# A change to a kernel

A Trainium2 kernel in Tile for eight cores. Each change is traced through the code before it is run; then its result is given, and at the end why.

## The inputs

From the reference program:

~~~python
D_MODEL = 2048
BATCH = 1
SEQ = 256
DEPTH = 1
N_META = 16
BLOCK = 128
PAD = BLOCK - N_META
ATT_WIDTH = D_MODEL // 2
ATT_HEAD_DIM = 64
ATT_Q_HEADS = ATT_WIDTH // ATT_HEAD_DIM
ATT_KV_HEADS = 2
ATT_GROUP = ATT_Q_HEADS // ATT_KV_HEADS
ATT_KV_WIDTH = ATT_KV_HEADS * ATT_HEAD_DIM
WINDOW = 128
ROPE_THETA = 10000.0
RET_WIDTH = D_MODEL - ATT_WIDTH
RET_HEAD_DIM = 256
RET_HEADS = RET_WIDTH // RET_HEAD_DIM
MIX_WIDTH = ATT_WIDTH + RET_WIDTH
SPLITS = [ATT_WIDTH,
          ATT_WIDTH + ATT_KV_WIDTH,
          ATT_WIDTH + 2 * ATT_KV_WIDTH,
          ATT_WIDTH + 2 * ATT_KV_WIDTH + RET_WIDTH,
          ATT_WIDTH + 2 * ATT_KV_WIDTH + 2 * RET_WIDTH,
          ATT_WIDTH + 2 * ATT_KV_WIDTH + 3 * RET_WIDTH]
IN_COLS = ATT_WIDTH + 2 * ATT_KV_WIDTH + 4 * RET_WIDTH
PEER_HEADS = 8
PEER_N_KEYS = 128
PEER_N_EXPERTS = PEER_N_KEYS * PEER_N_KEYS
PEER_D_KEY = 256
PEER_HALF = PEER_D_KEY // 2
PEER_TOPK = 16
PEER_TOKEN_BLOCK = 128
LN_EPS = 1e-5
def setup_float32(seed: int = 0) -> dict:
    key = jax.random.key(0)
    ks = jax.random.split(key, 16)
    nrm = lambda k, shape: jax.random.normal(k, shape, jnp.float32)
    x = nrm(ks[0], (BATCH, SEQ, D_MODEL))
    meta_tokens = nrm(ks[1], (N_META, D_MODEL))
    ln_in_g = 1.0 + 0.02 * nrm(ks[2], (D_MODEL,))
    ln_in_b = 0.02 * nrm(ks[3], (D_MODEL,))
    beta = DEEPNORM_BETA
    col_scale = jnp.concatenate([
        jnp.ones((ATT_WIDTH + ATT_KV_WIDTH,), jnp.float32),
        jnp.full((ATT_KV_WIDTH,), beta, jnp.float32),
        jnp.ones((2 * RET_WIDTH,), jnp.float32),
        jnp.full((RET_WIDTH,), beta, jnp.float32),
        jnp.ones((RET_WIDTH,), jnp.float32)])
    w_in = nrm(ks[4], (DEPTH, D_MODEL, IN_COLS)) * (D_MODEL ** -0.5) * col_scale
    att_sinks = 0.5 * nrm(ks[5], (DEPTH, ATT_Q_HEADS))
    w_out = nrm(ks[6], (DEPTH, MIX_WIDTH, D_MODEL)) * (MIX_WIDTH ** -0.5) * beta
    ln_mix_g = 1.0 + 0.02 * nrm(ks[7], (DEPTH, D_MODEL))
    ln_mix_b = 0.02 * nrm(ks[8], (DEPTH, D_MODEL))
    peer_wq = nrm(ks[9], (DEPTH, D_MODEL, PEER_HEADS * PEER_D_KEY)) * (D_MODEL ** -0.5)
    peer_subkeys = nrm(ks[10], (DEPTH, PEER_HEADS, 2, PEER_N_KEYS, PEER_HALF)) * (PEER_HALF ** -0.5)
    peer_u = nrm(ks[11], (DEPTH, PEER_N_EXPERTS, D_MODEL)) * (D_MODEL ** -0.5)
    peer_v = nrm(ks[12], (DEPTH, PEER_N_EXPERTS, D_MODEL)) * beta
    ln_ffn_g = 1.0 + 0.02 * nrm(ks[13], (DEPTH, D_MODEL))
    ln_ffn_b = 0.02 * nrm(ks[14], (DEPTH, D_MODEL))
    return {"x": x, "meta_tokens": meta_tokens, "ln_in_g": ln_in_g, "ln_in_b": ln_in_b,
            "w_in": w_in, "att_sinks": att_sinks, "w_out": w_out,
            "ln_mix_g": ln_mix_g, "ln_mix_b": ln_mix_b,
            "peer_wq": peer_wq, "peer_subkeys": peer_subkeys, "peer_u": peer_u, "peer_v": peer_v,
            "ln_ffn_g": ln_ffn_g, "ln_ffn_b": ln_ffn_b}
def setup_float32(seed=0):
    import zlib
    import numpy as np
    out = dict(_drawn_inputs(seed))
    spreads = {}
    factors = {'att_sinks': 8.0, 'ln_ffn_g': 2.779, 'ln_ffn_b': 2.788}
    for name, (base, spread) in spreads.items():
        noise = np.random.default_rng([zlib.crc32(name.encode()), seed]).standard_normal(out[name].shape)
        drawn = base * np.exp(spread * noise) if base else spread * noise
        out[name] = __import__('jax').numpy.asarray(drawn.astype(out[name].dtype))
    for name, factor in factors.items():
        out[name] = (out[name] * factor).astype(out[name].dtype)
    return out
def setup_inputs():
    return {k: jnp.asarray(v).astype(jnp.bfloat16) for k, v in setup_float32(0).items()}
~~~

## The kernel

This version passes the check below. Parts that the changes do not touch are left out, as marked.

~~~python
import ml_dtypes
import numpy as np
import concourse.bass as bass
import concourse.tile as tile
from concourse import mybir
BF = mybir.dt.bfloat16
F32 = mybir.dt.float32
F16 = mybir.dt.float16
U32 = mybir.dt.uint32
A = mybir.AluOpType
AF = mybir.ActivationFunctionType
AX = mybir.AxisListType
GROUPS = [list(range(8))]
ALL = ("core_a", "core_b", "hbm")
ALPHA = 2.0 ** 0.25
EPS = 1e-5
def input_shard_spec():
    return {
        "att_sinks": (None, ALL),
        "peer_wq": (None, None, ALL),
        "peer_subkeys": (None, ALL, None, None, None),
        "peer_u": (None, ALL, None),
        "peer_v": (None, ALL, None),
    }
def _tables():
# ... lines 26 to 39 left out
    mask = np.full((128, 400), -1e30, np.float32)
    qp, kp = q[:, None] + 16, np.arange(144)[None, :]
    d = qp - kp
    mask[:, :144][(d >= 0) & (d < 128)] = 0.0
    qp, kp = q[:, None] + 144, np.arange(256)[None, :] + 16
    d = qp - kp
    mask[:, 144:][(d >= 0) & (d < 128)] = 0.0
# ... lines 47 to 59 left out
    def angles(dh, rows):
        inv = (10000.0 ** (-np.arange(0, dh, 2, dtype=np.float32) / np.float32(dh))).astype(np.float32)
        return (inv[rows][:, None] * pos[None, :]).astype(np.float32)
    aa = angles(64, np.arange(128) % 32)
    ar = angles(256, np.arange(128))
    cf = np.concatenate([np.cos(aa), np.sin(aa), np.cos(ar), np.sin(ar)], 1).astype(np.float16)
    dec = np.zeros((4, 128, 640), np.float32)
    for h in range(4):
        g = 1.0 - 2.0 ** (-5.0 - h)
        for col, (k0, kn, q0, qn) in zip((0, 256, 512), ((0, 16, 16, 256), (16, 128, 16, 256), (144, 128, 144, 128))):
            rel = (q0 + np.arange(qn))[None, :] - (k0 + np.arange(kn))[:, None]
            dec[h, :kn, col:col + qn] = np.where(rel >= 0, np.exp(np.maximum(rel, 0) * np.log(g)), 0.0) / 16.0
    pc = np.zeros((8, 128, 4), np.float32)
# ... lines 73 to 77 left out
def kernel(tc, ins, outs):
# ... lines 79 to 93 left out
    def vec(k):
        return ins[k][0] if len(ins[k].shape) == 2 else ins[k][:]
    p0_cm = tc.sbuf_pool(name="p0", bufs=1)
    p0 = p0_cm.__enter__()
    stage_cm = tc.tile_pool(name="stage", bufs=3, side="right")
    stage = stage_cm.__enter__()
# ... lines 100 to 102 left out
    pmm = mm_cm.__enter__()
# ... lines 104 to 107 left out
    def mm(shape, dtype=F32):
        return pmm.tile(shape, dtype, name="mm", tag="mm")
    def tr(shape, dtype=BF):
        return ptr.tile(shape, dtype, name="tr", tag="tr")
    def wide(name, tag):
        return p0.tile([128, 2048], BF, name=name, tag=tag)
# ... lines 114 to 116 left out
    E = mybir.EngineType
# ... lines 118 to 120 left out
    xm = early.tile([128, 256], BF, name="xm")
    adma = nc.scalar.dma_start
    dma(out=xm[:], in_=ins["meta_tokens"].rearrange("t (q f) -> (t q) f", q=8))
    for h in range(2):
        dma(out=xt[0][:, 1024 * h:1024 * h + 1024], in_=x[0:128, 1024 * h:1024 * h + 1024])
    blkf = p0.tile([128, 128], F32, name="blkf")
    adma(out=blkf[:], in_=blk_d[:, :])
    ident_t = p0.tile([128, 128], BF, name="ident")
    adma(out=ident_t[:], in_=id_d[:, :])
    gbrow = p0.tile([16, 2, 128], BF, name="gbrow")
    adma(out=gbrow[:, 0, :], in_=ins["ln_in_g"].rearrange("(c p) -> c p", p=128))
    adma(out=gbrow[:, 1, :], in_=ins["ln_in_b"].rearrange("(c p) -> c p", p=128))
    warm = p0.tile([128, 1], F32, name="warm")
    nc.vector.memset(warm[:], 0.0)
    nc.scalar.activation(warm[:], warm[:], AF.Exp)
    sink = p0.tile([128, 2], BF, name="sink")
    adma(out=sink[:], in_=ins["att_sinks"][:, :].to_broadcast([128, 2]))
    cb = p0.tile([128, cb_np.shape[1]], BF, name="cb")
    adma(out=cb[:, 0:128], in_=cb_d[:, 0:128])
    gv = p0.tile([8, 6, 256], BF, name="gv", tag="part0")
    for n, k in enumerate(("ln_in_g", "ln_in_b", "ln_mix_g", "ln_mix_b", "ln_ffn_g", "ln_ffn_b")):
        adma(out=gv[:, n, :], in_=vec(k).rearrange("(q f) -> q f", q=8))
    for h in range(2):
        dma(out=xt[1][:, 1024 * h:1024 * h + 1024], in_=x[128:256, 1024 * h:1024 * h + 1024])
    un = []
    NAT = 6
    def load_u():
        m = len(un)
        if m < NAT:
            t = stage.tile([128, 2048], BF, name="un")
            dma(out=t[:], in_=u[128 * m:128 * m + 128, :])
            un.append(t)
    wkv = early.tile([128, 16, 128], BF, name="wkv")
    waq = early.tile([128, 16, 128], BF, name="waq")
    wnat = early.tile([128, 16, 384], BF, name="wnat")
    wo = [early.tile([128, 2048], BF, name=f"wo{k}") for k in range(2)]
    wrk = p0.tile([128, 16, 256], BF, name="wrk", tag="big0")
    wrq = p0.tile([128, 16, 256], BF, name="wrq", tag="big1")
    dma(out=wkv[:, :, 0:64], in_=wr[:, :, bass.ds(kv * 64 + 1024, 64)])
    dma(out=wkv[:, :, 64:128], in_=wr[:, :, bass.ds(kv * 64 + 1152, 64)])
    dma(out=waq[:], in_=wr[:, :, bass.ds(pid * 128, 128)])
    ca = early.tile([128, ca_np.shape[1]], BF, name="ca")
    dma(out=ca[:], in_=ca_d[:, :])
    cf = early.tile([128, cf_np.shape[1]], F16, name="cf")
# ... lines 165 to 168 left out
    dec = early.tile([128, 640], F16, name="dec")
    dma(out=wnat[:, :, 0:256], in_=wr[:, :, bass.ds(hd * 256 + 3328, 256)])
    dma(out=dec[:], in_=dec_d[bass.ds(hd, 1), :, :].rearrange("a p f -> (a p) f"))
    pc = p0.tile([128, 4], F32, name="pc")
# ... lines 173 to 176 left out
    xo = [early.tile([128, 256], BF, name=f"xo{j}") for j in range(2)]
# ... lines 178 to 182 left out
    skr = p0.tile([128, 2, 128], BF, name="skr")
# ... lines 184 to 188 left out
    neghalf = p0.tile([128, 1], F32, name="neghalf")
    nc.vector.memset(neghalf[:], -0.5)
    ebase = p0.tile([128, 16], F32, name="ebase")
    nc.vector.memset(ebase[:], float(np.exp(np.float64(1.0))))
    def rsqrt_eps(var_ap, name):
        ve = p0.tile([128, 1], F32, name=f"ve_{name}")
        nc.vector.tensor_scalar(ve[:], var_ap, EPS, None, A.add)
        rs = p0.tile([128, 1], F32, name=f"rs_{name}")
        nc.gpsimd.tensor_tensor(rs[:], ve[:], neghalf[:], A.pow)
        return rs
    gbc = p0.tile([128, 2, 16], F32, name="gbc")
    hT = early.tile([128, 16, 272], BF, name="hT")
    class Norm:
        def __init__(self, t, name):
            self.t, self.name = t, name
            self.st = early.tile([128, 4, 6], F32, name=f"st_{name}")
            self.mv = early.tile([128, 2], F32, name=f"mv_{name}")
        def stats(self, ks):
            for k in ks:
                nc.vector.bn_stats(self.st[:, k, :], self.t[:, 512 * k:512 * k + 512])
        def rstd(self):
            nc.vector.bn_aggr(self.mv[:], self.st[:])
            self.rs = rsqrt_eps(self.mv[:, 1:2], self.name)
        def apply(self):
            for h in range(2):
                hs = slice(1024 * h, 1024 * h + 1024)
                nc.vector.tensor_scalar(self.t[:, hs], self.t[:, hs], self.mv[:, 0:1], self.rs[:], A.subtract, A.mult)
    class Own:
        def __init__(self, src, name):
            self.src, self.name = src, name
        def local(self):
            st = p0.tile([128, 6], F32, name=f"ost_{self.name}")
            mv = p0.tile([128, 2], F32, name=f"omv_{self.name}")
            nc.vector.bn_stats(st[:], self.src)
            nc.vector.bn_aggr(mv[:], st[:])
            nc.vector.scalar_tensor_tensor(mv[:, 1:2], mv[:, 0:1], mv[:, 0:1], mv[:, 1:2], A.mult, A.add)
            self.mv = mv
        def combine(self):
            self.ps = tr([128, 2], F32)
            nc.tensor.matmul(self.ps[:], lhsT=blkf[:], rhs=self.mv[:], start=True, stop=True)
        def rstd(self):
            m2 = p0.tile([128, 4], F32, name=f"om2_{self.name}")
            nc.vector.tensor_copy(m2[:, 0:2], self.ps[:])
            nc.vector.scalar_tensor_tensor(m2[:, 2:3], m2[:, 0:1], m2[:, 0:1], m2[:, 1:2], A.mult, A.subtract)
            nc.vector.tensor_scalar(m2[:, 3:4], m2[:, 2:3], -1.0, EPS, A.mult, A.add)
            rs = p0.tile([128, 1], F32, name=f"ors_{self.name}")
            nc.gpsimd.tensor_tensor(rs[:], m2[:, 3:4], neghalf[:], A.pow)
            self.mean, self.rs = m2[:, 0:1], rs
        def centre(self, tmp, n):
            nc.vector.scalar_tensor_tensor(tmp, self.src, self.mean, gb[:, n, :], A.subtract, A.mult)
        def scale(self, tmp, dst, n):
            nc.vector.scalar_tensor_tensor(dst, tmp, self.rs[:], gb[:, n + 1, :], A.mult, A.add)
    uT = []
    evac = [0]
    def transpose_u(engines):
        m = len(uT)
        ut = p0.tile([128, 16, 128], BF, name="ut", tag=f"ut{m}")
        uT.append(ut)
        for b in range(2):
            ps = putr.tile([128, 8, 128], BF, name="ups")
            for c in range(8):
                s = 1024 * b + 128 * c
                nc.tensor.transpose(ps[:, c, :], un[m][:, s:s + 128], ident)
            if engines[b] == "v":
                nc.vector.tensor_copy(ut[:, 8 * b:8 * b + 8, :], ps[:])
            else:
                nc.scalar.copy(ut[:, 8 * b:8 * b + 8, :], ps[:])
        load_u()
    def evac_h(dst, ps, c, eng):
        if eng == "a":
            nc.scalar.activation(dst, ps, AF.Identity, bias=gbc[:, 1, c:c + 1], scale=gbc[:, 0, c:c + 1])
        else:
            nc.vector.tensor_scalar(dst, ps, gbc[:, 0, c:c + 1], gbc[:, 1, c:c + 1], A.mult, A.add)
    cols = ((0, 144), (144, 128))
    spans = ((0, 16), (16, 128), (144, 128))
    kT = early.tile([128, 272], BF, name="kT")
    qT = early.tile([128, 256], BF, name="qT")
    rk = early.tile([128, 2, 272], BF, name="rk")
    rq = early.tile([128, 2, 256], BF, name="rq")
    av = [None] * 3
    rv = [early.tile([16 if k == 0 else 128, 256], BF, name=f"rv{k}") for k in range(3)]
    gate = [early.tile([128, 128], F32, name=f"gate{j}") for j in range(2)]
    sinkf = p0.tile([128, 4], F32, name="sinkf")
    mixT = [early.tile([128, 2, 128], BF, name=f"mixT{j}") for j in range(2)]
    gb = p0.tile([128, 6, 256], BF, name="gb")
    pre = [p0.tile([128, 256], F32, name=f"pre{j}") for j in range(2)]
    h1 = [p0.tile([128, 256], F32, name=f"h1_{j}") for j in range(2)]
    part = [None, None]
    recv = [None, None]
    def scratch(name):
        return early.tile([128, 144], F32, name=name, tag=name)
    class KV:
        def __init__(self, j):
            self.j = j
        def proj(self):
            t0, n = cols[self.j]
            ps = mm([128, 144])
            for c in range(16):
                nc.tensor.matmul(ps[:, :n], lhsT=wkv[:, c, :], rhs=hT[:, c, t0:t0 + n], start=c == 0, stop=c == 15)
            self.raw = early.tile([128, 144], BF, name=f"rawkv{self.j}")
            nc.scalar.copy(self.raw[:, :n], ps[:, :n])
        def turn(self):
            j, raw = self.j, self.raw
            t0, n = cols[j]
            self.ps2 = ps2 = mm([128, 2, 144])
            nc.tensor.matmul(ps2[:, 0, :n], lhsT=dupm, rhs=raw[:, :n], start=True, stop=True)
            nc.tensor.matmul(ps2[:, 1, :n], lhsT=rotm, rhs=raw[:, :n], start=True, stop=True)
            tps = []
            for k, (s0, sn) in (((0, (0, 16)), (1, (16, 128))) if j == 0 else ((2, (0, 128)),)):
                tp = tr([128, 64])
                nc.tensor.transpose(tp[:sn, :], raw[64:128, s0:s0 + sn], ident[64:128, 64:128])
                tps.append((k, sn, tp))
            for k, sn, tp in tps:
                av[k] = early.tile([128, 64], BF, name=f"av{k}")
                nc.scalar.copy(av[k][:sn, :], tp[:sn, :])
        def rope(self):
            t0, n = cols[self.j]
            ps2 = self.ps2
            a, b = scratch("ra"), scratch("rb")
            nc.vector.tensor_tensor(a[:, :n], ps2[:, 0, :n], cosa[:, t0:t0 + n], A.mult)
            nc.vector.tensor_tensor(b[:, :n], ps2[:, 1, :n], sina[:, t0:t0 + n], A.mult)
            nc.vector.tensor_tensor(kT[:, t0:t0 + n], a[:, :n], b[:, :n], A.add)
    class Q:
        def __init__(self, j):
            self.j = j
        def proj(self):
            t0 = 16 + 128 * self.j
            self.ps = mm([128, 128])
            for c in range(16):
                nc.tensor.matmul(self.ps[:], lhsT=waq[:, c, :], rhs=hT[:, c, t0:t0 + 128], start=c == 0, stop=c == 15)
            self.raw = early.tile([128, 128], BF, name=f"rawq{self.j}")
            nc.scalar.copy(self.raw[:], self.ps[:])
        def turn(self):
            self.rot = mm([128, 128])
            nc.tensor.matmul(self.rot[:], lhsT=perm, rhs=self.raw[:], start=True, stop=True)
        def rope(self):
            t0 = 16 + 128 * self.j
            rot = self.rot
            a, b = scratch("ra"), scratch("rb")
            nc.vector.tensor_tensor(a[:, :128], self.ps[:], cosa[:, t0:t0 + 128], A.mult)
            nc.vector.tensor_tensor(b[:, :128], rot[:], sina[:, t0:t0 + 128], A.mult)
            nc.vector.tensor_tensor(qT[:, 128 * self.j:128 * self.j + 128], a[:, :128], b[:, :128], A.add)
    def ret_proj(w, t0, n):
        ps = mm([128, 2, 144])
        for e in range(2):
            for c in range(16):
                nc.tensor.matmul(ps[:, e, :n], lhsT=w[:, c, 128 * e:128 * e + 128], rhs=hT[:, c, t0:t0 + n], start=c == 0, stop=c == 15)
        return ps
    def ret_rope(ps, dst, d0, t0, n):
        a = early.tile([128, 2, 144], F32, name="qa", tag="qa")
        b = early.tile([128, 2, 144], F32, name="qb", tag="qb")
        cs = cosr[:, t0:t0 + n].unsqueeze(1).to_broadcast([128, 2, n])
        sn = sinr[:, t0:t0 + n].unsqueeze(1).to_broadcast([128, 2, n])
        nc.vector.tensor_tensor(a[:, :, :n], ps[:, :, :n], cs, A.mult)
        nc.vector.tensor_tensor(b[:, :, :n], ps[:, :, :n], sn, A.mult)
        nc.vector.tensor_tensor(dst[:, 0, d0:d0 + n], a[:, 0, :n], b[:, 1, :n], A.subtract)
        nc.vector.tensor_tensor(dst[:, 1, d0:d0 + n], a[:, 1, :n], b[:, 0, :n], A.add)
    def rv_proj(j):
        t0 = 16 + 128 * j
        ps = mm([128, 256])
        for c in range(16):
            nc.tensor.matmul(ps[:], lhsT=hT[:, c, t0:t0 + 128], rhs=wnat[:, c, 0:256], start=c == 0, stop=c == 15)
        nc.scalar.copy(rv[1 + j][:], ps[:])
    def rg_proj(j):
        t0 = 16 + 128 * j
        ps = mm([128, 128])
        for c in range(16):
            nc.tensor.matmul(ps[:], lhsT=hT[:, c, t0:t0 + 128], rhs=wnat[:, c, 256:384], start=c == 0, stop=c == 15)
        th = early.tile([128, 128], F32, name=f"th{j}")
        nc.scalar.activation(th[:], ps[:], AF.Tanh, scale=0.5)
        nc.vector.scalar_tensor_tensor(gate[j][:], th[:], 1.0, ps[:], A.add, A.mult)
    def rv_meta():
        ps = mm([16, 256])
        for c in range(16):
            nc.tensor.matmul(ps[:], lhsT=hT[:, c, 0:16], rhs=wnat[:, c, 0:256], start=c == 0, stop=c == 15)
        nc.scalar.copy(rv[0][:], ps[:])
    class Att:
        def __init__(self, j):
            self.j = j
            self.n, self.k0 = ((144, 0), (256, 16))[j]
        def scores(self):
            j, n, k0 = self.j, self.n, self.k0
            ss = early.tile([128, 2, n], F32, name=f"ss{j}")
            for h in range(2):
                hs = slice(64 * h, 64 * h + 64)
                sc = mm([128, n])
                nc.tensor.matmul(sc[:], lhsT=qT[hs, 128 * j:128 * j + 128], rhs=kT[hs, k0:k0 + n], start=True, stop=True)
                nc.vector.scalar_tensor_tensor(ss[:, h, :], sc[:], 0.125, mask[:, 144 * j:144 * j + n], A.mult, A.add)
            sm = early.tile([128, 12], F32, name=f"sm{j}")
            nc.vector.reduce_max(sm[:, 0:2], ss[:], axis=AX.X)
            nc.vector.scalar_tensor_tensor(sm[:, 2:4], sm[:, 0:2], -1.0, sinkf[:, 2:4], A.mult, A.min)
            nc.vector.tensor_tensor(sm[:, 6:8], sm[:, 2:4], sinkf[:, 0:2], A.add)
            p = early.tile([128, 2, n], BF, name=f"p{j}")
            for h in range(2):
                nc.scalar.activation(p[:, h, :], ss[:, h, :], AF.Exp, bias=sm[:, 2 + h:3 + h], accum_out=sm[:, 4 + h:5 + h])
            nc.scalar.activation(sm[:, 6:8], sm[:, 6:8], AF.Exp)
            self.sm, self.p = sm, p
        def probs(self):
            sm, p = self.sm, self.p
            nc.vector.tensor_tensor(sm[:, 8:10], sm[:, 4:6], sm[:, 6:8], A.add)
            nc.vector.reciprocal(sm[:, 10:12], sm[:, 8:10])
            for h in range(2):
                nc.vector.tensor_scalar(p[:, h, :], p[:, h, :], sm[:, 10 + h:11 + h], None, A.mult)
        def turn(self):
            j, p = self.j, self.p
            pt = tr([128, 2, 2, 128])
            self.sp = ((0, 16, 0), (16, 128, 1)) if j == 0 else ((0, 128, 1), (128, 128, 2))
            for a, (s0, sn, k) in enumerate(self.sp):
                for h in range(2):
                    nc.tensor.transpose(pt[:sn, a, h, :], p[:, h, s0:s0 + sn], ident)
            pts = early.tile([128, 2, 2, 128], BF, name=f"pts{j}")
            if j == 0:
                nc.vector.tensor_copy(pts[:16, 0, :, :], pt[:16, 0, :, :])
                nc.vector.tensor_copy(pts[:, 1, :, :], pt[:, 1, :, :])
            else:
                nc.vector.tensor_copy(pts[:], pt[:])
            self.pts = pts
        def out(self):
            o = mm([128, 128])
            for h in range(2):
                for a, (s0, sn, k) in enumerate(self.sp):
                    nc.tensor.matmul(o[64 * h:64 * h + 64, :], lhsT=av[k][:sn, :], rhs=self.pts[:sn, a, h, :], start=a == 0, stop=a == 1)
            nc.scalar.copy(mixT[self.j][:, 0, :], o[:])
    class Ret:
        def __init__(self, j):
            self.j = j
        def scores(self):
            j = self.j
            js = slice(128 * j, 128 * j + 128)
            at = early.tile([128, 3, 128], BF, name=f"at{j}")
            ps = mm([128, 3, 128])
            for k, (t0, n) in enumerate(spans[:2 + j]):
                for e in range(2):
                    nc.tensor.matmul(ps[:n, k, :], lhsT=rk[:, e, t0:t0 + n], rhs=rq[:, e, js], start=e == 0, stop=e == 1)
            nc.vector.tensor_tensor(at[:16, 0, :], ps[:16, 0, :], dec[:16, js], A.mult)
            d0 = 256 + 128 * j
            nc.vector.tensor_tensor(at[:, 1:2 + j, :].rearrange("p a b -> p (a b)"), ps[:, 1:2 + j, :].rearrange("p a b -> p (a b)"), dec[:, d0:d0 + 128 + 128 * j], A.mult)
            self.at = at
        def values(self):
            j = self.j
            ps = mm([128, 256])
            for k, (t0, n) in enumerate(spans[:2 + j]):
                nc.tensor.matmul(ps[:], lhsT=self.at[:n, k, :], rhs=rv[k][:n, :], start=k == 0, stop=k == 1 + j)
            st = early.tile([128, 6], F32, name=f"gst{j}")
            mv = early.tile([128, 2], F32, name=f"gmv{j}")
            nc.vector.bn_stats(st[:], ps[:])
            nc.vector.bn_aggr(mv[:], st[:])
            self.rs = rsqrt_eps(mv[:, 1:2], f"gn{j}")
            self.mv = mv
            o1 = early.tile([128, 128], F32, name=f"o1_{j}")
            nc.vector.tensor_scalar(o1[:], ps[:, 0:128], pc[:, 1:2], None, A.mult)
            nc.vector.scalar_tensor_tensor(o1[:], ps[:, 128:256], pc[:, 2:3], o1[:], A.mult, A.add)
            self.o1 = o1
        def gated(self):
            j, o1 = self.j, self.o1
            nc.vector.scalar_tensor_tensor(o1[:], o1[:], self.mv[:, 0:1], gate[j][:], A.subtract, A.mult)
            ob = early.tile([128, 128], BF, name=f"ob_{j}")
            nc.vector.tensor_scalar(ob[:], o1[:], self.rs[:], 0.5, A.mult, A.mult)
            rT = tr([128, 128])
            nc.tensor.transpose(rT[:], ob[:], ident)
            nc.vector.tensor_copy(mixT[j][:, 1, :], rT[:])
    def make_gb():
        for n in range(3):
            ps = mm([128, 2, 256])
            for k in range(2):
                nc.tensor.matmul(ps[:, k, :], lhsT=eighth[:8, :], rhs=gv[:, 2 * n + k, :], start=True, stop=True)
            nc.scalar.copy(gb[:, 2 * n:2 * n + 2, :], ps[:])
    def exchange(j):
        with tc.collective(replica_groups=GROUPS, shared_outs=[recv[j][:]], sems=1) as cc:
            (sem,) = cc.sems
            inc = cc.remote_dma_broadcast_einops(recv[j][:], part[j][:], remote_sem=sem, rearrange="R (S p) f -> S (R p) f")
            cc.wait_inc(sem, inc, acquire=[recv[j][:]])
    def fold(j, base, out):
        ps = tr([128, 256], F32)
        for q in range(8):
            nc.tensor.matmul(ps[:], lhsT=sel[:, q, :], rhs=recv[j][:, 256 * q:256 * q + 256], start=q == 0, stop=q == 7)
        nc.vector.scalar_tensor_tensor(out, base, ALPHA, ps[:], A.mult, A.add)
    def w_out_tile(j):
        part[j] = wide(f"mp{j}", f"part{j}")
        recv[j] = wide(f"mr{j}", f"recv{j}")
        for d in range(4):
            ps = mm([128, 512])
            for k in range(2):
                nc.tensor.matmul(ps[:], lhsT=mixT[j][:, k, :], rhs=wo[k][:, 512 * d:512 * d + 512], start=k == 0, stop=k == 1)
            if d % 2:
                nc.vector.tensor_copy(part[j][:, 512 * d:512 * d + 512], ps[:])
            else:
                nc.scalar.copy(part[j][:, 512 * d:512 * d + 512], ps[:])
        exchange(j)
    h1g = [[None, None], [None, None]]
    def h1_norm(j, stage):
        if stage == 0:
            h1_norm.o[j] = Own(pre[j][:], f"mix{j}")
            h1_norm.o[j].local()
            h1_norm.o[j].combine()
            return
        o = h1_norm.o[j]
        o.rstd()
        o.centre(pre[j][:], 2)
        o.scale(pre[j][:], h1[j][:], 2)
        h1_norm.hb[j] = [p0.tile([128, 256], BF, name=f"h1b{j}{k}") for k in range(2)]
        nc.vector.tensor_copy(h1_norm.hb[j][0][:], h1[j][:])
        nc.vector.tensor_tensor(h1_norm.hb[j][1][:], h1[j][:], h1_norm.hb[j][0][:], A.subtract)
    h1_norm.o, h1_norm.hb = [None, None], [None, None]
    def h1_send(j):
        for k in range(2):
            hb = h1_norm.hb[j][k]
            ps = tr([128, 2, 128])
            for f in range(2):
                nc.tensor.transpose(ps[:, f, :], hb[:, 128 * f:128 * f + 128], ident)
            ht = p0.tile([128, 16, 16], BF, name=f"h1t{j}{k}")
            nc.vector.tensor_copy(ht[:].rearrange("p (q f) t -> p f q t", f=2), ps[:].rearrange("p f (t q) -> p f q t", q=8))
            h1_send.ht[j, k] = ht
        both = p0.tile([128, 2, 8, 16, 16], BF, name=f"h1g{j}", tag=f"big{j}")
        h1g[j][:] = [both[:, n, :, :, :] for n in range(2)]
        with tc.collective(replica_groups=GROUPS, shared_outs=h1g[j], sems=2) as cc:
            incs = []
            for k in range(2):
                g, ht = h1g[j][k], h1_send.ht[j, k]
                incs.append(cc.remote_dma_broadcast_einops(g.rearrange("p r c t -> p r (c t)"), ht[:].rearrange("p c t -> p (c t)"), remote_sem=cc.sems[k], repeat="R p f -> S p R f"))
            for k in range(2):
                cc.wait_inc(cc.sems[k], incs[k], acquire=[h1g[j][k]])
    h1_send.ht = {}
    n0, n1, nm = Norm(xt[0], "x0"), Norm(xt[1], "x1"), Own(xm[:], "xm")
    nm.local()
    nm.combine()
    n0.stats((0, 1))
    nm.rstd()
    n0.stats((2, 3))
    n0.rstd()
    g_ps = putr.tile([128, 2, 16], BF, name="ups")
    for k in range(2):
        nc.tensor.transpose(g_ps[:, k, :], gbrow[:, k, :], ident[:16, :16])
    nc.vector.tensor_copy(gbc[:], g_ps[:])
    xmn = early.tile([128, 256], BF, name="xmn")
    nc.vector.tensor_scalar(xmn[:], xm[:], nm.mean, nm.rs[:], A.subtract, A.mult)
    mps = tr([128, 2, 128])
    for f in range(2):
        nc.tensor.transpose(mps[:, f, :], xmn[:, 128 * f:128 * f + 128], ident)
    n0.apply()
    def turn_x(t, alloc):
        hps = []
        for g in range(4):
            ps = alloc(g)
            for c in range(4 * g, 4 * g + 4):
                nc.tensor.transpose(ps[:, c % 4, :], t[:, 128 * c:128 * c + 128], ident)
            hps.append(ps)
        return hps
    hps = turn_x(xt[0], lambda g: mm([128, 4, 128], BF))
    hm = early.tile([128, 16, 16], F32, name="hm")
    nc.vector.tensor_tensor(hm[:].rearrange("p (k f) t -> p f k t", f=2), mps[:].rearrange("p f (t k) -> p f k t", k=8), gbc[:, 0, :].rearrange("p (k f) -> p f k", f=2).unsqueeze(3).to_broadcast([128, 2, 8, 16]), A.mult)
    nc.vector.tensor_tensor(hT[:, :, 0:16], hm[:], gbc[:, 1, :].unsqueeze(2).to_broadcast([128, 16, 16]), A.add)
    for g in (0, 1, 2, 3):
        for c in range(4 * g, 4 * g + 4):
            evac_h(hT[:, c, 16:144], hps[g][:, c % 4, :], c, "va"[g % 2])
    kv0, kv1, q0, q1 = KV(0), KV(1), Q(0), Q(1)
    a0, a1, r0, r1 = Att(0), Att(1), Ret(0), Ret(1)
    n1.stats(range(4))
    n1.rstd()
    n1.apply()
    kv0.proj()
    q0.proj()
    hps = turn_x(xt[1], lambda g: putr.tile([128, 4, 128], BF, name="ups") if g < 2 else tr([128, 4, 128]))
    for g in (0, 1, 2, 3):
        for c in range(4 * g, 4 * g + 4):
            evac_h(hT[:, c, 144:272], hps[g][:, c % 4, :], c, "va"[g % 2])
    kv0.turn()
    q0.turn()
    kv0.rope()
    q0.rope()
    nc.vector.tensor_copy(sinkf[:, 0:2], sink[:])
    nc.vector.tensor_scalar(sinkf[:, 2:4], sink[:], -1.0, None, A.mult)
    rkp0 = ret_proj(wrk, 0, 144)
    a0.scores()
    kv1.proj()
    ret_rope(rkp0, rk, 0, 0, 144)
    q1.proj()
    a0.probs()
    rqp0 = ret_proj(wrq, 16, 128)
    kv1.turn()
    a0.turn()
    ret_rope(rqp0, rq, 0, 16, 128)
    kv1.rope()
    q1.turn()
    q1.rope()
    make_gb()
    a0.out()
    r0.scores()
    rv_proj(0)
    rv_meta()
    a1.scores()
    r0.values()
    rg_proj(0)
    r0.gated()
    w_out_tile(0)
    load_u()
    dma(out=skr[:], in_=sk.rearrange("a n c -> n a c"))
    oj = [Own(xo[j][:], f"in{j}") for j in range(2)]
    for o in oj:
        o.local()
    a1.probs()
    rkp1 = ret_proj(wrk, 144, 128)
    for j in range(2):
        oj[j].combine()
        oj[j].rstd()
    a1.turn()
    ret_rope(rkp1, rk, 144, 144, 128)
    rqp1 = ret_proj(wrq, 144, 128)
    for j in range(2):
        oj[j].centre(pre[j][:], 0)
        oj[j].scale(pre[j][:], pre[j][:], 0)
    a1.out()
    fold(0, pre[0][:], pre[0][:])
    h1_norm(0, 0)
    ret_rope(rqp1, rq, 128, 144, 128)
    r1.scores()
    wq_r = wq.rearrange("(c p) n -> p c n", p=128)
    wqs = [p0.tile([128, 8, 256], BF, name=f"wqs{k}", tag=f"wq{'AB'[k]}") for k in range(2)]
    for k in range(2):
        adma(out=wqs[k][:], in_=wq_r[:, 8 * k:8 * k + 8, :])
    rv_proj(1)
    h1_norm(0, 1)
    rg_proj(1)
    r1.values()
    h1_send(0)
    transpose_u("aa")
    r1.gated()
    w_out_tile(1)
    transpose_u("aa")
    transpose_u("av")
    nc.scalar.activation(warm[:], warm[:], AF.Gelu)
    early_cm.__exit__(None, None, None)
    late_cm = tc.tile_pool(name="late", bufs=1, reuse_waits="tile")
    late = late_cm.__enter__()
    vt = {}
    def load_v(m):
        if 4 <= m < 7:
            t = stage.tile([128, 2048], BF, name="un")
        elif m < 4:
            t = late.tile([128, 2048], BF, name=f"v{m}")
        else:
            t = p0.tile([128, 2048], BF, name=f"v{m}", tag=f"ut{m - 7}")
        if m == 0:
            nc.gpsimd.tensor_copy(t[:, 0:1], h1g[0][1][:, 0, 0, 0:1])
        dma(out=t[:], in_=v[128 * m:128 * m + 128, :])
        vt[m] = t
    for m in range(4):
        load_v(m)
    skT = late.tile([128, 2, 128], BF, name="skT")
    ps = tr([128, 2, 128])
    for k in range(2):
        nc.tensor.transpose(ps[:, k, :], skr[:, k, :], ident)
    nc.scalar.copy(skT[:], ps[:])
    iota16 = late.tile([128, 16], F32, name="iota16")
    nc.gpsimd.iota(iota16[:], pattern=[[1, 16]], base=0, channel_multiplier=0, allow_small_or_imprecise_dtypes=True)
    iota_i2 = late.tile([128, 128, 16], BF, name="iota_i2")
    iota_m = late.tile([128, 16, 128], BF, name="iota_m")
    class Route:
        def __init__(self, j):
            self.j = j
        def q(self, k):
            if k == 0:
                self.qps = [mm([128, 128]) for _ in range(2)]
            for p in range(2):
                for c in range(16):
                    nc.tensor.matmul(self.qps[p][:], lhsT=wqs[c // 8][:, c % 8, 128 * p:128 * p + 128], rhs=h1g[self.j][k][:, :, c, :], start=k + c == 0, stop=k == 1 and c == 15)
            if k == 0:
                return
            self.qhl = late.tile([128, 2, 2, 128], BF, name=f"qhl{self.j}")
            for p in range(2):
                nc.vector.tensor_copy(self.qhl[:, 0, p, :], self.qps[p][:])
                nc.vector.tensor_tensor(self.qhl[:, 1, p, :], self.qps[p][:], self.qhl[:, 0, p, :], A.subtract)
        def scores(self):
            sps = mm([128, 2, 128])
            for p in range(2):
                for k in range(2):
                    nc.tensor.matmul(sps[:, p, :], lhsT=self.qhl[:, k, p, :], rhs=skT[:, p, :], start=k == 0, stop=k == 1)
            self.s0 = late.tile([128, 2, 128], F32, name=f"s0{self.j}")
            nc.vector.tensor_copy(self.s0[:], sps[:])
        def topk(self):
            j, s0 = self.j, self.s0
            s1 = late.tile([128, 2, 128], F32, name=f"s1{j}", tag=f"scr{j}")
            tv = late.tile([128, 2, 16], F32, name=f"tv{j}")
            ti = late.tile([128, 2, 16], U32, name=f"ti{j}")
            for p in range(2):
                nc.vector.max(tv[:, p, 0:8], s0[:, p, :])
            for p in range(2):
                nc.vector.match_replace(s1[:, p, :], tv[:, p, 0:8], s0[:, p, :], -3.0e38)
            for p in range(2):
                nc.vector.max(tv[:, p, 8:16], s1[:, p, :])
            cand = late.tile([128, 16, 16], F32, name=f"cand{j}")
            nc.vector.tensor_tensor(cand[:], tv[:, 0, :].unsqueeze(2).to_broadcast([128, 16, 16]), tv[:, 1, :].unsqueeze(1).to_broadcast([128, 16, 16]), A.add)
            cf2 = cand[:].rearrange("p a b -> p (a b)")
            cand1 = late.tile([128, 256], F32, name=f"cand1{j}", tag=f"cnd{j}")
            fv = late.tile([128, 16], F32, name=f"fv{j}")
            fi = late.tile([128, 16], U32, name=f"fi{j}")
            nc.vector.max(fv[:, 0:8], cf2)
            nc.vector.max_index(ti[:, 0, 0:8], tv[:, 0, 0:8], s0[:, 0, :])
            nc.vector.match_replace(cand1[:], fv[:, 0:8], cf2, -3.0e38)
            nc.vector.max_index(ti[:, 0, 8:16], tv[:, 0, 8:16], s1[:, 0, :])
            nc.vector.max(fv[:, 8:16], cand1[:])
            nc.vector.max_index(ti[:, 1, 0:8], tv[:, 1, 0:8], s0[:, 1, :])
            ge = late.tile([128, 16], F32, name=f"ge{j}")
            nc.vector.tensor_scalar(ge[:], fv[:], fv[:, 0:1], None, A.subtract)
            nc.gpsimd.tensor_tensor(ge[:], ebase[:], ge[:], A.pow)
            nc.vector.max_index(fi[:, 0:8], fv[:, 0:8], cf2)
            nc.vector.max_index(fi[:, 8:16], fv[:, 8:16], cand1[:])
            nc.vector.max_index(ti[:, 1, 8:16], tv[:, 1, 8:16], s1[:, 1, :])
            ab = late.tile([128, 2, 16], U32, name=f"ab{j}")
            nc.vector.tensor_single_scalar(ab[:, 0, :], fi[:], 4, A.logical_shift_right)
            nc.vector.tensor_single_scalar(ab[:, 1, :], fi[:], 15, A.bitwise_and)
            tif = late.tile([128, 2, 16], F32, name=f"tif{j}")
            nc.vector.tensor_copy(tif[:], ti[:])
            abf = late.tile([128, 2, 16], F32, name=f"abf{j}")
            nc.vector.tensor_copy(abf[:], ab[:])
            pkt = late.tile([128, 3, 16], BF, name=f"pkt{j}")
            idf = late.tile([128, 2, 16], F32, name=f"idf{j}")
            oh = [late.tile([128, 16, 16], F32, name=f"oh{j}{p}", tag=(f"scr{j}", f"cnd{j}")[p]) for p in range(2)]
            for p in range(2):
                nc.vector.tensor_tensor(oh[p][:], abf[:, p, :].unsqueeze(2).to_broadcast([128, 16, 16]), iota16[:].unsqueeze(1).to_broadcast([128, 16, 16]), A.is_equal)
            for p in range(2):
                nc.vector.tensor_tensor(oh[p][:], oh[p][:], tif[:, p, :].unsqueeze(1).to_broadcast([128, 16, 16]), A.mult)
            for p in range(2):
                nc.vector.reduce_sum(idf[:, p, :], oh[p][:], axis=AX.X)
            sm = late.tile([128, 4], F32, name=f"rsm{j}")
            nc.vector.reduce_sum(sm[:, 1:2], ge[:], axis=AX.X)
            nc.vector.tensor_copy(pkt[:, 0:2, :], idf[:])
            nc.vector.reciprocal(sm[:, 2:3], sm[:, 1:2])
            nc.vector.tensor_scalar(pkt[:, 2, :], ge[:], sm[:, 2:3], None, A.mult)
            self.pkt = pkt
        def pack(self):
            tp = tr([16, 3, 128])
            for k in range(3):
                nc.tensor.transpose(tp[:, k, :], self.pkt[:, k, :], ident)
            self.rsend = late.tile([16, 384], BF, name=f"rsend{self.j}")
            nc.vector.tensor_copy(self.rsend[:], tp[:].rearrange("p a b -> p (a b)"))
    aT = late.tile([128, 16, 2, 128], BF, name="aT")
    def stage_a(tiles):
        ps = mm([128, 4, 128])
        for n, (j, m) in enumerate(tiles):
            for c in range(16):
                nc.tensor.matmul(ps[:, n, :], lhsT=uT[m][:, c, :], rhs=h1g[j][0][:, :, c, :], start=c == 0, stop=c == 15)
        js, ms = sorted({j for j, _ in tiles}), sorted({m for _, m in tiles})
        n = len(tiles)
        if len(js) == 1:
            nc.scalar.activation(aT[:, ms[0]:ms[-1] + 1, js[0], :], ps[:, :n, :], AF.Gelu)
        else:
            nc.scalar.activation(aT[:, ms[0]:ms[-1] + 1, :, :].rearrange("p m j t -> p (m j) t"), ps[:, :n, :], AF.Gelu)
    class Gates:
        def __init__(self, j):
            self.j = j
            self.bm = {}
            self.ps = {}
        def first(self, rt):
            j = self.j
            self.rt = rt
            am = late.tile([128, 16, 128], BF, name=f"am{j}")
            i1l = late.tile([128, 128], BF, name=f"i1l{j}")
            nc.vector.tensor_scalar(i1l[:], rt[:, 0:128], pc[:, 0:1], None, A.subtract)
            nc.vector.tensor_tensor(am[:], i1l[:].unsqueeze(1).to_broadcast([128, 16, 128]), iota_m[:], A.is_equal)
            nc.vector.tensor_tensor(am[:], am[:], rt[:, 256:384].unsqueeze(1).to_broadcast([128, 16, 128]), A.mult)
            self.am = am
        def onehot(self, k):
            bm = late.tile([128, 128, 16], BF, name="bm", tag=f"bm{k % 3}")
            nc.vector.tensor_tensor(bm[:], self.rt[:, 128 + 16 * k:144 + 16 * k].unsqueeze(1).to_broadcast([128, 128, 16]), iota_i2[:], A.is_equal)
            self.bm[k] = bm
        def scatter(self, k):
            if k % 2 == 0:
                self.ps[k // 2] = putr.tile([128, 32, 16], F32, name="ups")
            for t in range(16):
                nc.tensor.matmul(self.ps[k // 2][:, 16 * (k % 2) + t, :], lhsT=self.bm[k][:, :, t], rhs=self.am[:, :, 16 * k + t], start=True, stop=True)
        def keep(self, g):
            if g == 0:
                self.sb = late.tile([128, 16, 128], BF, name=f"gs{self.j}")
            nc.scalar.copy(self.sb[:, :, 32 * g:32 * g + 32].rearrange("p m t -> p t m"), self.ps[g][:])
        def weight(self):
            w = aT[:, :, self.j, :]
            nc.vector.tensor_tensor(w, self.sb[:], w, A.mult)
        def weight_now(self, g):
            w = aT[:, :, self.j, 32 * g:32 * g + 32]
            nc.vector.tensor_tensor(w, self.ps[g][:].rearrange("p t m -> p m t"), w, A.mult)
    def stage_b_wide(j, hook):
        part[j] = wide(f"fp{j}", f"part{j}")
        recv[j] = wide(f"fr{j}", f"recv{j}")
        ps = [mm([128, 512]) for _ in range(4)]
        for m in range(16):
            for d in range(4):
                nc.tensor.matmul(ps[d][:], lhsT=aT[:, m, j, :], rhs=vt[m][:, 512 * d:512 * d + 512], start=m == 0, stop=m == 15)
            hook(m)
        for d in range(4):
            (nc.scalar.copy, nc.vector.tensor_copy)[d % 2](part[j][:, 512 * d:512 * d + 512], ps[d][:])
    def stage_b(j, d):
# ... lines 781 to 783 left out
        ps = mm([128, 512])
        for m in range(16):
            nc.tensor.matmul(ps[:], lhsT=aT[:, m, j, :], rhs=vt[m][:, 512 * d:512 * d + 512], start=m == 0, stop=m == 15)
        if d == 3:
            nc.scalar.copy(part[j][:, 512 * d:512 * d + 256], ps[:, 0:256])
# ... lines 789 to 791 left out
    class Finish:
        def __init__(self, j):
            self.j = j
        def first(self):
            j = self.j
            fold(j, h1[j][:], pre[j][:])
            self.o = Own(pre[j][:], f"ffn{j}")
            self.o.local()
        def second(self):
            j, o = self.j, self.o
            o.combine()
            o.rstd()
            o.centre(pre[j][:], 4)
            yb = late.tile([128, 256], BF, name=f"yb{j}")
            o.scale(pre[j][:], yb[:], 4)
            ev = late.tile([128, 8, 256], BF, name=f"every{j}", tag=f"am{j}")
            with tc.collective(replica_groups=GROUPS, shared_outs=[ev[:]], sems=1) as cc:
                (sem,) = cc.sems
                inc = cc.remote_dma_broadcast_einops(ev[:], yb[:], remote_sem=sem, repeat="R p f -> S p R f")
                cc.wait_inc(sem, inc, acquire=[ev[:]])
            dma(out=out[128 * j:128 * j + 128, :].rearrange("(r t) (q f) -> (t q) r f", r=8, q=8), in_=ev[:])
    ro0, ro1, ga0, ga1, f0, f1 = Route(0), Route(1), Gates(0), Gates(1), Finish(0), Finish(1)
    ro0.q(0)
    stage_a([(0, 0), (0, 1)])
    ro0.q(1)
    transpose_u("aa")
    fold(1, pre[1][:], pre[1][:])
    ro0.scores()
    h1_norm(1, 0)
    stage_a([(0, 2), (0, 3)])
    h1_norm(1, 1)
    transpose_u("aa")
    h1_send(1)
    transpose_u("aa")
    nc.gpsimd.iota(iota_i2[:], pattern=[[1, 128], [0, 16]], base=0, channel_multiplier=0, allow_small_or_imprecise_dtypes=True)
    nc.gpsimd.iota(iota_m[:], pattern=[[1, 16], [0, 128]], base=0, channel_multiplier=0, allow_small_or_imprecise_dtypes=True)
    for m in range(NAT, 16):
        uT.append(p0.tile([128, 16, 128], BF, name="ut", tag=f"ut{m}"))
    for i, (j, k) in enumerate(((0, 0), (0, 1), (1, 0), (1, 1))):
        nc.gpsimd.tensor_copy(h1_send.ht[j, k][:, 0, 0:1], h1g[j][k][:, 0, 0, 0:1])
        nc.gpsimd.tensor_copy(uT[NAT][:, 0, i:i + 1], h1_send.ht[j, k][:, 0, 0:1])
    for m in range(NAT, 16):
        nc.sync.dma_start_transpose(out=uT[m][:], in_=u[128 * m:128 * m + 128, :])
    ro0.topk()
    stage_a([(0, 4), (0, 5)])
    ro1.q(0)
    ro1.q(1)
    ro1.scores()
    stage_a([(1, 0), (1, 1), (1, 2), (1, 3)])
    ro1.topk()
    stage_a([(1, 4), (1, 5)])
    for m in range(4, 9):
        load_v(m)
    flag = late.tile([128, 16], BF, name="flag")
    for m in range(NAT, 16):
        nc.gpsimd.tensor_copy(flag[:, m:m + 1], uT[m][:, 0, 0:1])
    rt = [late.tile([128, 384], BF, name=f"rt_{j}") for j in range(2)]
    for j in range(2):
        nc.gpsimd.tensor_copy(rt[j][:, NAT:16], flag[:, NAT:16])
    for m in range(6, 12, 2):
        stage_a([(j, n) for n in (m, m + 1) for j in range(2)])
    ro0.pack()
    ro1.pack()
    with tc.collective(replica_groups=GROUPS, shared_outs=[t[:] for t in rt], sems=2) as cc:
        incs = [cc.remote_dma_broadcast_einops(rt[j][:], (ro0, ro1)[j].rsend[:], remote_sem=cc.sems[j], repeat="R p f -> S (R p) f") for j in range(2)]
        for j in range(2):
            cc.wait_inc(cc.sems[j], incs[j], acquire=[rt[j][:]])
    for m in range(9, 16):
        load_v(m)
    ga0.first(rt[0])
    ga0.onehot(0)
    ga0.onehot(1)
    stage_a([(0, 12), (1, 12), (0, 13), (1, 13)])
    stage_a([(0, 14), (1, 14), (0, 15), (1, 15)])
    for k in range(8):
        ga0.scatter(k)
        if k < 6:
            ga0.onehot(k + 2)
        if k % 2:
            ga0.keep(k // 2)
    ga0.weight()
    ga1.first(rt[1])
    ga1.onehot(0)
    ga1.onehot(1)
    def hook(m):
        k = m // 2
        if m % 2:
            ga1.scatter(k)
            if k + 2 < 8:
                ga1.onehot(k + 2)
            if k % 2:
                ga1.weight_now(k // 2)
# ... lines 884 to 893 left out
    f1.second()
    order.__exit__(None, None, None)
    for cm in (late_cm, putr_cm, mm_cm, tr_cm, stage_cm, p0_cm):
        cm.__exit__(None, None, None)
~~~

## The check

Each version is built for the chip and then run in the instruction-level simulator with its race detector on. The run must end, and the outputs must be finite and agree with the reference within bounds. A version can fail by a data race, a semaphore race, a deadlock, NaN or inf, wrong values, a read of memory that it has not written, or a refusal by the build. The simulator fills memory that was never written with NaN and refuses most reads of bytes that still belong to an earlier tile. Tile gives a tile its slot at its first write; tiles of one tag take their slots in the order in which the code first writes them, while other ready work may be reordered; a deadlock over slots is found when the kernel is built.

## Change 1, to the kernel above

~~~diff
--- before.py
+++ after.py
@@ -137,7 +137,7 @@
     adma(out=sink[:], in_=ins["att_sinks"][:, :].to_broadcast([128, 2]))
     cb = p0.tile([128, cb_np.shape[1]], BF, name="cb")
     adma(out=cb[:, 0:128], in_=cb_d[:, 0:128])
-    gv = p0.tile([8, 6, 256], BF, name="gv", tag="part0")
+    gv = p0.tile([8, 6, 256], BF, name="gv", tag="part1")
     for n, k in enumerate(("ln_in_g", "ln_in_b", "ln_mix_g", "ln_mix_b", "ln_ffn_g", "ln_ffn_b")):
         adma(out=gv[:, n, :], in_=vec(k).rearrange("(q f) -> q f", q=8))
     for h in range(2):
@@ -293,6 +293,8 @@
             self.ps2 = ps2 = mm([128, 2, 144])
             nc.tensor.matmul(ps2[:, 0, :n], lhsT=dupm, rhs=raw[:, :n], start=True, stop=True)
             nc.tensor.matmul(ps2[:, 1, :n], lhsT=rotm, rhs=raw[:, :n], start=True, stop=True)
+        def turn_v(self):
+            j, raw = self.j, self.raw
             tps = []
             for k, (s0, sn) in (((0, (0, 16)), (1, (16, 128))) if j == 0 else ((2, (0, 128)),)):
                 tp = tr([128, 64])
@@ -509,6 +511,13 @@
             for k in range(2):
                 cc.wait_inc(cc.sems[k], incs[k], acquire=[h1g[j][k]])
     h1_send.ht = {}
+    zero = p0.tile([128, 128], BF, name="zero")
+    nc.vector.memset(zero[:], 0.0)
+    def filler(n):
+        ps = tr([128, 128], F32)
+        for _ in range(n):
+            nc.tensor.matmul(ps[:], lhsT=zero[:], rhs=zero[:], start=True, stop=True)
+    filler(48)
     n0, n1, nm = Norm(xt[0], "x0"), Norm(xt[1], "x1"), Own(xm[:], "xm")
     nm.local()
     nm.combine()
@@ -543,46 +552,49 @@
             evac_h(hT[:, c, 16:144], hps[g][:, c % 4, :], c, "va"[g % 2])
     kv0, kv1, q0, q1 = KV(0), KV(1), Q(0), Q(1)
     a0, a1, r0, r1 = Att(0), Att(1), Ret(0), Ret(1)
+    nc.vector.tensor_copy(sinkf[:, 0:2], sink[:])
+    nc.vector.tensor_scalar(sinkf[:, 2:4], sink[:], -1.0, None, A.mult)
+    kv0.proj()
+    q0.proj()
+    kv0.turn()
+    q0.turn()
+    filler(10)
     n1.stats(range(4))
     n1.rstd()
+    kv0.rope()
     n1.apply()
-    kv0.proj()
-    q0.proj()
+    q0.rope()
     hps = turn_x(xt[1], lambda g: putr.tile([128, 4, 128], BF, name="ups") if g < 2 else tr([128, 4, 128]))
     for g in (0, 1, 2, 3):
         for c in range(4 * g, 4 * g + 4):
             evac_h(hT[:, c, 144:272], hps[g][:, c % 4, :], c, "va"[g % 2])
-    kv0.turn()
-    q0.turn()
-    kv0.rope()
-    q0.rope()
-    nc.vector.tensor_copy(sinkf[:, 0:2], sink[:])
-    nc.vector.tensor_scalar(sinkf[:, 2:4], sink[:], -1.0, None, A.mult)
+    a0.scores()
     rkp0 = ret_proj(wrk, 0, 144)
-    a0.scores()
     kv1.proj()
     ret_rope(rkp0, rk, 0, 0, 144)
     q1.proj()
     a0.probs()
+    kv0.turn_v()
     rqp0 = ret_proj(wrq, 16, 128)
     kv1.turn()
     a0.turn()
     ret_rope(rqp0, rq, 0, 16, 128)
+    q1.turn()
+    rv_proj(0)
     kv1.rope()
-    q1.turn()
     q1.rope()
-    make_gb()
     a0.out()
     r0.scores()
-    rv_proj(0)
     rv_meta()
-    a1.scores()
     r0.values()
     rg_proj(0)
+    kv1.turn_v()
     r0.gated()
     w_out_tile(0)
+    a1.scores()
     load_u()
     dma(out=skr[:], in_=sk.rearrange("a n c -> n a c"))
+    make_gb()
     oj = [Own(xo[j][:], f"in{j}") for j in range(2)]
     for o in oj:
         o.local()
@@ -591,48 +603,50 @@
     for j in range(2):
         oj[j].combine()
         oj[j].rstd()
+    oj[0].centre(pre[0][:], 0)
+    oj[0].scale(pre[0][:], pre[0][:], 0)
     a1.turn()
     ret_rope(rkp1, rk, 144, 144, 128)
     rqp1 = ret_proj(wrq, 144, 128)
-    for j in range(2):
-        oj[j].centre(pre[j][:], 0)
-        oj[j].scale(pre[j][:], pre[j][:], 0)
     a1.out()
     fold(0, pre[0][:], pre[0][:])
     h1_norm(0, 0)
+    rv_proj(1)
+    h1_norm(0, 1)
+    h1_send(0)
     ret_rope(rqp1, rq, 128, 144, 128)
     r1.scores()
+    rg_proj(1)
+    r1.values()
+    oj[1].centre(pre[1][:], 0)
+    oj[1].scale(pre[1][:], pre[1][:], 0)
+    transpose_u("aa")
+    r1.gated()
+    w_out_tile(1)
     wq_r = wq.rearrange("(c p) n -> p c n", p=128)
     wqs = [p0.tile([128, 8, 256], BF, name=f"wqs{k}", tag=f"wq{'AB'[k]}") for k in range(2)]
     for k in range(2):
         adma(out=wqs[k][:], in_=wq_r[:, 8 * k:8 * k + 8, :])
-    rv_proj(1)
-    h1_norm(0, 1)
-    rg_proj(1)
-    r1.values()
-    h1_send(0)
     transpose_u("aa")
-    r1.gated()
-    w_out_tile(1)
-    transpose_u("aa")
-    transpose_u("av")
     nc.scalar.activation(warm[:], warm[:], AF.Gelu)
     early_cm.__exit__(None, None, None)
     late_cm = tc.tile_pool(name="late", bufs=1, reuse_waits="tile")
     late = late_cm.__enter__()
     vt = {}
     def load_v(m):
-        if 4 <= m < 7:
+        if 6 <= m < 9:
             t = stage.tile([128, 2048], BF, name="un")
-        elif m < 4:
+        elif m < 6:
             t = late.tile([128, 2048], BF, name=f"v{m}")
         else:
-            t = p0.tile([128, 2048], BF, name=f"v{m}", tag=f"ut{m - 7}")
+            t = p0.tile([128, 2048], BF, name=f"v{m}", tag=f"ut{m - 9}")
         if m == 0:
             nc.gpsimd.tensor_copy(t[:, 0:1], h1g[0][1][:, 0, 0, 0:1])
+        if m == 6:
+            nc.gpsimd.tensor_copy(t[:, 0:1], rt[1][:, 0:1])
         dma(out=t[:], in_=v[128 * m:128 * m + 128, :])
         vt[m] = t
-    for m in range(4):
+    for m in range(6):
         load_v(m)
     skT = late.tile([128, 2, 128], BF, name="skT")
     ps = tr([128, 2, 128])
@@ -641,8 +655,10 @@
     nc.scalar.copy(skT[:], ps[:])
     iota16 = late.tile([128, 16], F32, name="iota16")
     nc.gpsimd.iota(iota16[:], pattern=[[1, 16]], base=0, channel_multiplier=0, allow_small_or_imprecise_dtypes=True)
-    iota_i2 = late.tile([128, 128, 16], BF, name="iota_i2")
-    iota_m = late.tile([128, 16, 128], BF, name="iota_m")
+    iota_i2 = p0.tile([128, 128, 16], BF, name="iota_i2", tag="part0")
+    nc.gpsimd.iota(iota_i2[:], pattern=[[1, 128], [0, 16]], base=0, channel_multiplier=0, allow_small_or_imprecise_dtypes=True)
+    iota_m = p0.tile([128, 16, 128], BF, name="iota_m", tag="recv0")
+    nc.gpsimd.iota(iota_m[:], pattern=[[1, 16], [0, 128]], base=0, channel_multiplier=0, allow_small_or_imprecise_dtypes=True)
     class Route:
         def __init__(self, j):
             self.j = j
@@ -814,17 +830,16 @@
     ro0.q(0)
     stage_a([(0, 0), (0, 1)])
     ro0.q(1)
+    fold(1, pre[1][:], pre[1][:])
+    h1_norm(1, 0)
+    ro0.scores()
     transpose_u("aa")
-    fold(1, pre[1][:], pre[1][:])
-    ro0.scores()
-    h1_norm(1, 0)
-    stage_a([(0, 2), (0, 3)])
     h1_norm(1, 1)
-    transpose_u("aa")
+    stage_a([(0, 2)])
     h1_send(1)
-    transpose_u("aa")
-    nc.gpsimd.iota(iota_i2[:], pattern=[[1, 128], [0, 16]], base=0, channel_multiplier=0, allow_small_or_imprecise_dtypes=True)
-    nc.gpsimd.iota(iota_m[:], pattern=[[1, 16], [0, 128]], base=0, channel_multiplier=0, allow_small_or_imprecise_dtypes=True)
+    ro0.topk()
+    for _ in range(3):
+        transpose_u("aa")
     for m in range(NAT, 16):
         uT.append(p0.tile([128, 16, 128], BF, name="ut", tag=f"ut{m}"))
     for i, (j, k) in enumerate(((0, 0), (0, 1), (1, 0), (1, 1))):
@@ -832,32 +847,31 @@
         nc.gpsimd.tensor_copy(uT[NAT][:, 0, i:i + 1], h1_send.ht[j, k][:, 0, 0:1])
     for m in range(NAT, 16):
         nc.sync.dma_start_transpose(out=uT[m][:], in_=u[128 * m:128 * m + 128, :])
-    ro0.topk()
-    stage_a([(0, 4), (0, 5)])
+    stage_a([(0, 3), (0, 4), (0, 5)])
     ro1.q(0)
     ro1.q(1)
     ro1.scores()
     stage_a([(1, 0), (1, 1), (1, 2), (1, 3)])
     ro1.topk()
     stage_a([(1, 4), (1, 5)])
-    for m in range(4, 9):
-        load_v(m)
+    ro0.pack()
+    for m in range(6, 10, 2):
+        stage_a([(j, n) for n in (m, m + 1) for j in range(2)])
+    ro1.pack()
     flag = late.tile([128, 16], BF, name="flag")
     for m in range(NAT, 16):
         nc.gpsimd.tensor_copy(flag[:, m:m + 1], uT[m][:, 0, 0:1])
+    nc.gpsimd.tensor_copy(flag[:, NAT - 1:NAT], aT[:, 9, 1, 0:1])
     rt = [late.tile([128, 384], BF, name=f"rt_{j}") for j in range(2)]
     for j in range(2):
-        nc.gpsimd.tensor_copy(rt[j][:, NAT:16], flag[:, NAT:16])
-    for m in range(6, 12, 2):
-        stage_a([(j, n) for n in (m, m + 1) for j in range(2)])
-    ro0.pack()
-    ro1.pack()
+        nc.gpsimd.tensor_copy(rt[j][:, NAT - 1:16], flag[:, NAT - 1:16])
     with tc.collective(replica_groups=GROUPS, shared_outs=[t[:] for t in rt], sems=2) as cc:
         incs = [cc.remote_dma_broadcast_einops(rt[j][:], (ro0, ro1)[j].rsend[:], remote_sem=cc.sems[j], repeat="R p f -> S (R p) f") for j in range(2)]
         for j in range(2):
             cc.wait_inc(cc.sems[j], incs[j], acquire=[rt[j][:]])
-    for m in range(9, 16):
+    for m in range(6, 16):
         load_v(m)
+    stage_a([(0, 10), (1, 10), (0, 11), (1, 11)])
     ga0.first(rt[0])
     ga0.onehot(0)
     ga0.onehot(1)
~~~

### Trace

1. The hunks, in order.
- gv's tag goes from `part0` to `part1` in p0.
- `KV.turn` is split: the dupm/rotm matmuls stay, and the av transposes and copies go to `turn_v`.
- New p0 tile `zero` (256 bytes per partition), new `filler(n)` into a `tr` PSUM tile, and `filler(48)`.
- Middle schedule: sinkf earlier, q0/kv0 turn and rope earlier, `filler(10)`, `a0.scores` before `rkp0`, `a1.scores` and `make_gb` after `w_out_tile(0)`.
- Second middle block: pre[0] and pre[1] centred separately, `h1_send(0)` earlier, wqs loads later, two `transpose_u` calls instead of three.
- load_v: 0..5 in late, 6..8 in stage `un`, 9..15 in ut0..ut6, and v6 gated on `rt[1]`.
- iota_i2 and iota_m go to p0 tags `part0` and `recv0`, written at once.
- Late order: transposes 1 + 3, topk earlier, regrouped stage_a, packs earlier, a flag column from aT, and v6..v15 after the collective.

2. gv in part1. Does a later tenant come before its last reader? Tenants of part1 in order of first write: gv, mp1 from `w_out_tile(1)`, then fp1. gv's only reader is `make_gb()`, now after `w_out_tile(0)` but before `w_out_tile(1)`. mp0 takes part0, which gv no longer holds. gb's first reader is `oj[0].centre(pre[0][:], 0)`, placed after `make_gb()`. Nothing circular here.

3. turn and turn_v. `turn` still binds `j, raw`, `t0, n` and `self.ps2`; `turn_v` binds `j, raw`. `a0.out()` reads av[0] and av[1]: `kv0.turn_v()` stands before it and writes rows :16 and :128, the rows that are read. `a1.out()` reads av[2]: `kv1.turn_v()` stands after `rg_proj(0)`, earlier. rawkv0 and rawkv1 are separate names, so the delay overwrites nothing.

4. filler. Operands are BF SBUF `zero[:]`, memset by VectorE first; the output is F32 [128,128], 512 bytes in one bank, written by TensorE only with start=True each time. The Trainium skill's PSUM page says matmuls complete in program order, so the repeated writes are ordered. No one reads the tile. Could it hold a slot for ever? Its accessors are its own matmuls, so it frees after the last one. Its bits cannot spoil a later group, because the visible groups open with start and transposes overwrite.

5. mm slots in the middle. The held tiles around `rv_proj(0)` are q1.ps, kv1.ps2 and q1.rot, plus rqp0 until its rope. The pool's bufs are in a left-out line. Does any release depend on the blocked tile? kv1.rope and q1.rope need only `kv1.turn()` and `q1.turn()`, whose matmuls precede rv_proj(0) on TensorE; rqp0's rope needs only its projection. A wait for a slot there therefore ends. Before it, q0.ps, kv0.ps2 and q0.rot are released by kv0.rope and q0.rope, and the turn_x between uses putr and tr.

6. Producers of the moved reads. kv0.proj reads hT columns 0..143 and q0.proj 16..143, all written by the evacuations before them. a0.scores reads kT 0..143, qT 0..127 and sinkf: all earlier. a1.scores reads kT 16..271 and qT 128..255, after kv1.rope and q1.rope. r0.values has rv_proj(0) and rv_meta before it; r1.values has rv_proj(1). r0.gated and r1.gated have their rg_proj first. fold(0) reads pre[0] after its scale; fold(1) reads pre[1] after its own scale.

7. h1_send(0) earlier. h1g0 takes tag big0, formerly wrk, 16*256*2 = 8192 bytes; h1g0 is 2*8*16*16*2 = 8192. wrk's last reader is `rkp1 = ret_proj(wrk, 144, 128)`, before it. h1g1 in big1 follows rqp1, wrq's last reader. Does the collective order change? It remains exchange 0, send 0, exchange 1, send 1 on every core. r1's pow on GpSimd may queue behind send 0, but send 0 depends on exchange 0 only.

8. transpose_u count. Two in the middle give uT[0], uT[1]; `stage_a([(0, 0), (0, 1)])` uses those. The third precedes `stage_a([(0, 2)])`. Three more give 3, 4, 5, before `stage_a([(0, 3), (0, 4), (0, 5)])`. The length is 6 when `range(NAT, 16)` appends, so indices stay right. un[5]'s load now queues behind v0..v5, which wait on h1g[0] and on early tiles whose readers end at `w_out_tile(1)`; neither needs un[5].

9. iota tiles. part0 tenants: mp0, iota_i2, fp0. Is mp0 still being sent when GpSimd writes? exchange(0)'s send reads mp0, and that tracked read must finish before mp0's slot is released to iota_i2. Onehots read iota_i2 until hook(m=11), where k+2 = 7. fp0's first write is the copy after the m loop, as printed, so the last reader is earlier. recv0 tenants from `w_out_tile(0)` on: mr0 (read by fold(0)), iota_m (last read in `ga1.first(rt[1])`), fr0, whose exchange comes later and names recv[j] in shared_outs. Each iota precedes its readers and writes SBUF from GpSimd, which is allowed. Left-out lines 781-783 and 789-791 belong to stage_b and are not needed for this.

10. Space. late gains v4 and v5, 8192 bytes, and loses the two iota tiles, 2*4096 = 8192. Only `zero` adds 256 bytes in p0. The full total cannot be formed.

11. v placements. v6..v8 take the three stage buffers after un[3..5], whose transposes are all earlier. v9..v15 take ut0..ut6: v14 in ut5 follows `stage_a([(1, 4), (1, 5)])`; v15 in ut6 follows the stage_a of 6 and 7 and the flag copy. v10 in ut1 follows stage_a of (1,1). The gate `rt[1][:, 0:1]` is written by the collective before load_v(6), and the name `rt` is bound by then. load_v(0..5) never evaluates it.

12. Flag. `aT[:, 9, 1, 0:1]` is written by the m=8 trip of `range(6, 10, 2)`, which covers 8 and 9. flag columns 5..15 are all written: 5 from aT, 6..15 from uT. rt copies exactly 5:16. Columns 0..4 stay unread.

13. Crossbar against remote writes. The skill's hang page demands that remote writes be kept apart from transposes. The ht/h1g copies into uT[NAT] still precede the transposes, and all h1 sends precede those copies. Receiving h1g1 from every peer implies they had received this core's mp1. The flags from uT[6..15] still precede rt, so no peer write into rt arrives early. v loads are plain DMAs.

14. stage_a shapes. Three tiles use ps[:, :3] and aT[:, 3:6, 0]; one tile uses aT[:, 2:3, 0]. Pairs cover 6 to 9, then 10 and 11 after the collective, then 12 to 15. For j=1: 0..3, then 4, 5. All 32 aT blocks are written once, before weighting. topk for 0 needs ro0.scores and iota16, both earlier.

15. Forecast: no fault followed from the printed lines. The riskiest new access is iota_i2 in the slot of mp0 and fp0; the fp0 side is closed by the copies after `hook(m)`, the mp0 side by the tracked read of the send. What remains is unseen bufs values and the 256 bytes. The version should pass.

Verdict before the run: it passes the check (chance of passing: 82 in 100).

### Result

The version passed the check.

## Why change 1 passed

A near version deadlocked:

~~~text
concourse.bass_interp.DeadlockException: Deadlock detected!
Tile mp0_701 (needed by I-706, InstTensorCopy from kernel.py::478) is waiting for a slot of tag 'part0' of pool 'p0' (bufs=1); all of that tag's slots are held by gv_136.
Tile mm_725 (needed by I-726, InstMatmult from kernel.py::377) is waiting for a slot of tag 'mm' (without tag= or offset=, a tile's tag is its name) of pool 'pmm' (bufs=4); all of that tag's slots are held by mm_703, mm_707, mm_711, mm_715.
[cut]
~~~

From that version to this one (the hunks that bear on the fault; 2 others are left out):

~~~diff
--- before.py
+++ after.py
@@ -138,5 +138,5 @@
     cb = p0.tile([128, cb_np.shape[1]], BF, name="cb")
     adma(out=cb[:, 0:128], in_=cb_d[:, 0:128])
-    gv = p0.tile([8, 6, 256], BF, name="gv", tag="part0")
+    gv = p0.tile([8, 6, 256], BF, name="gv", tag="part1")
     for n, k in enumerate(("ln_in_g", "ln_in_b", "ln_mix_g", "ln_mix_b", "ln_ffn_g", "ln_ffn_b")):
         adma(out=gv[:, n, :], in_=vec(k).rearrange("(q f) -> q f", q=8))
~~~

The easiest place to break is `make_gb()`, which now runs after `w_out_tile(0)`. It holds the only readers of `gv`, so `gv` keeps its slot until those matmuls finish. `w_out_tile(0)` first writes `mp0`, tagged `part0`, in its copies out of PSUM. With `tag="part1"`, `gv` leaves that slot free. The next `part1` tenant is `mp1`, first written in `w_out_tile(1)`, after `make_gb()`.

The near version differs here only in `tag="part0"`. Its message shows `mp0_701` waiting for `part0`, "held by gv_136". The copies could not run, so four `mm` tiles (`mm_703`, `mm_707`, `mm_711`, `mm_715`) filled the pool's four slots. These are likely the tiles of the four `d` trips. `mm_725`, likely in the later `a1.scores()`, could then get none, and `make_gb()` needs `mm` slots after it.

The passing kernel before the change kept `part0` safely because `make_gb()` stood before `w_out_tile(0)`. The deciding rule comes from the task's statement of slots and from the message: one tag's tiles are first written in code order, and with `bufs=1` the earlier tile must be released first. The deadlock was found at build time, so nothing reached a chip.

The trace in hindsight. The forecast was right. Step 2 decided it: it lists the `part1` tenants as `gv`, `mp1`, `fp1` and places `make_gb()` between the two `w_out_tile` calls.

The recounts agree: 8192 bytes for `wrk` and `h1g0`, 4096 for each iota tile, the last `onehot` issued at m=11, flag columns 5 to 15 written, 32 `aT` blocks.

Step 5 left the `mm` count open; the message gives `bufs=4`, and its four held tiles before `rv_proj(0)` fit exactly, with releases that do not need the fifth. Step 8's place for the load of `un[5]` rests on initial `load_u` calls that are left out. Step 10's total could not be formed; the pass settles that space sufficed.

To carry over. When a reader moves later past the first write of another tile with the same single-slot tag, list the tag's tenants in first-write order. Check that every reader of each tenant comes before the next tenant's first write.
